# A change to a kernel

A Trainium2 kernel in raw Bass. Each change is traced through the code before it is run; then its result is given, and at the end why.

## The inputs

From the reference program:

~~~python
D_MODEL = 2048
BATCH = 1
SEQ = 128
DEPTH = 1
DEC_BATCH = 1
DEC_SEQ = 128
PAST_LEN = 128
GRID_W = 64
NA_HEADS = 8
HEAD_DIM = 128
NA_WIDTH = NA_HEADS * HEAD_DIM
FOURIER_GROUPS = 4
FOURIER_GROUP_DIM = 256
FOURIER_WIDTH = FOURIER_GROUPS * FOURIER_GROUP_DIM
WIN_ROWS_MAX = 8
WIN_COLS = 16
N_GROUPS = 4
EXPERTS_PER_GROUP = 4
N_EXPERTS = N_GROUPS * EXPERTS_PER_GROUP
TOP_K_FINE = 2
EXPERT_HIDDEN = 512
N_MOD = 6
IN_WIDTH = FOURIER_WIDTH + 3 * NA_WIDTH + 2 * D_MODEL
Q_BLOCK = 128
EPS = 1e-6
NEG_INF = -1e30
kernel_name = "hybrid_fnet_natten_hmoe_diffusion_step"
_drawn_inputs = setup_inputs
def setup_inputs(seed: int = 0) -> dict:
    key = jax.random.key(seed)
    ks = jax.random.split(key, 24)
    f32 = jnp.float32
    def nrm(k, shape, scale):
        return jax.random.normal(k, shape, f32) * scale
    cache_shape = (DEC_BATCH, DEPTH, PAST_LEN, NA_HEADS, HEAD_DIM)
    return {
        "x_prompt": nrm(ks[0], (BATCH, SEQ, D_MODEL), 1.0),
        "x_sample": nrm(ks[1], (DEC_BATCH, DEC_SEQ, D_MODEL), 1.0),
        "cache_k_ctx": nrm(ks[2], cache_shape, 1.0),
        "cache_v_ctx": nrm(ks[3], cache_shape, 1.0),
        "c": nrm(ks[4], (DEC_BATCH, D_MODEL), 1.0),
        "c_ctx": nrm(ks[5], (D_MODEL,), 1.0),
        "norm1_g": 1.0 + nrm(ks[6], (DEPTH, D_MODEL), 0.02),
        "norm2_g": 1.0 + nrm(ks[7], (DEPTH, D_MODEL), 0.02),
        "w_ada": nrm(ks[8], (DEPTH, D_MODEL, N_MOD * D_MODEL), 0.5 * D_MODEL ** -0.5),
        "b_ada": nrm(ks[9], (DEPTH, N_MOD * D_MODEL), 0.01),
        "w_in": nrm(ks[10], (DEPTH, D_MODEL, IN_WIDTH), D_MODEL ** -0.5),
        "b_in": nrm(ks[11], (DEPTH, IN_WIDTH), 0.01),
        "w_fourier": nrm(ks[12], (DEPTH, FOURIER_WIDTH, D_MODEL), FOURIER_WIDTH ** -0.5),
        "w_na_o": nrm(ks[13], (DEPTH, NA_WIDTH, D_MODEL), NA_WIDTH ** -0.5),
        "rpb": nrm(ks[14], (DEPTH, NA_HEADS, 2 * WIN_ROWS_MAX - 1, 2 * WIN_COLS - 1), 0.02),
        "w_out": nrm(ks[15], (DEPTH, D_MODEL, D_MODEL), D_MODEL ** -0.5),
        "w_router_group": nrm(ks[16], (DEPTH, D_MODEL, N_GROUPS), D_MODEL ** -0.5),
        "b_router_group": nrm(ks[17], (DEPTH, N_GROUPS), 0.01),
        "w_router_expert": nrm(ks[18], (DEPTH, D_MODEL, N_EXPERTS), D_MODEL ** -0.5),
        "b_router_expert": nrm(ks[19], (DEPTH, N_EXPERTS), 0.01),
        "w_exp_gate": nrm(ks[20], (DEPTH, N_EXPERTS, D_MODEL, EXPERT_HIDDEN), D_MODEL ** -0.5),
        "w_exp_up": nrm(ks[21], (DEPTH, N_EXPERTS, D_MODEL, EXPERT_HIDDEN), D_MODEL ** -0.5),
        "w_exp_down": nrm(ks[22], (DEPTH, N_EXPERTS, EXPERT_HIDDEN, D_MODEL), EXPERT_HIDDEN ** -0.5),
        "final_norm_g": 1.0 + nrm(ks[23], (D_MODEL,), 0.02),
    }
def setup_inputs(seed=0):
    import zlib
    import numpy as np
    out = dict(_drawn_inputs(seed))
    spreads = {}
    factors = {'cache_k_ctx': 2.994,
     'norm1_g': 2.919,
     'norm2_g': 6.919,
     'b_ada': 4.295,
     'b_in': 6.191,
     'rpb': 8.0,
     'b_router_group': 8.0,
     'b_router_expert': 8.0,
     'final_norm_g': 2.877}
    for name, (base, spread) in spreads.items():
        noise = np.random.default_rng([zlib.crc32(name.encode()), seed]).standard_normal(out[name].shape)
        drawn = base * np.exp(spread * noise) if base else spread * noise
        out[name] = __import__('jax').numpy.asarray(drawn.astype(out[name].dtype))
    for name, factor in factors.items():
        out[name] = (out[name] * factor).astype(out[name].dtype)
    return out
~~~

## The kernel

This version passes the check below. Parts that the changes do not touch are left out, as marked.

~~~python
from contextlib import ExitStack
import numpy as np
import concourse.bass as bass
from concourse import mybir
ALU = mybir.AluOpType
ACT = mybir.ActivationFunctionType
F32 = mybir.dt.float32
F32R = mybir.dt.float32r
X = mybir.AxisListType.X
P = 128
TOK = 128
NS = 2
D = 2048
KD = D // P
COL = 512
HEADS, HD = 8, 128
NA = HEADS * HD
FW, FG, FGD = 1024, 4, 256
KF = FW // P
GRID_W, ROWS, WIN = 64, 2, 16
NG, EPG, NE, EH = 4, 4, 16, 512
# ... lines 22 to 24 left out
LOAD_K, UNIT_K = 4, 2
RAW, AHEAD = 4, 4
ARAW = 4
MRAW = 11
# ... lines 29 to 33 left out
C_DFTN = C_ID + P
# ... lines 35 to 51 left out
def shape_constants():
# ... lines 53 to 62 left out
    col = np.arange(GRID_W)
# ... lines 64 to 72 left out
        for row in (GFIN_ROW, 16 + GFIN_ROW):
# ... lines 74 to 87 left out
        self.engine, self.sem, self.base, self.n = engine, sem, 0, 0
# ... lines 89 to 93 left out
def backbone_step(nc, x_prompt, x_sample, cache_k, cache_v, c, c_ctx, norm1_g, norm2_g, w_ada, b_ada,
                  w_in, b_in, w_fourier, w_na_o, rpb, w_out, w_rg, b_rg, w_re, b_re, w_gate, w_up,
                  w_down, final_g, constants, routing, y_prompt, y_sample, new_k, new_v):
    ada_v = w_ada.rearrange("l (p k) n -> p (l k) n", k=KD)
    in_v = w_in.rearrange("l (k p) n -> p (l k) n", p=P)
    fo_v = w_fourier.rearrange("l (k p) n -> p (l k) n", p=P)
    na_v = w_na_o.rearrange("l (k p) n -> p (l k) n", p=P)
    out_v = w_out.rearrange("l (k p) n -> p (l k) n", p=P)
    gate_v = w_gate.rearrange("l e (p k) n -> p (l e) (k n)", k=KD)
    up_v = w_up.rearrange("l e (p k) n -> p (l e) (k n)", k=KD)
# ... lines 104 to 108 left out
    x_v = [x_prompt.rearrange("a t n -> (a t) n"), x_sample.rearrange("a t n -> (a t) n")]
    y_v = [y_prompt.rearrange("a t n -> (a t) n"), y_sample.rearrange("a t n -> (a t) n")]
# ... lines 111 to 116 stand in the diff
            at[0] += size
            return at[0] - size
        def place(name, shape, offset, dt=F32):
            return nc.alloc_sbuf_tensor_at(name, shape, dt, offset=offset).ap()
        def own(name, shape, dt=F32):
            size = 4 * int(np.prod(shape[1:]))
            return place(name, shape, region((size + 31) // 32 * 32), dt)
        def sem(name):
            return ctx.enter_context(nc.semaphore(name))
        KB = 1024
# ... lines 127 to 133 left out
        raw = own("raw", [P, RAW, LOAD_K, COL])
        mraw = place("mraw", [P, 2 * RAW, LOAD_K * COL], M)
        A, F, B = region(32 * KB), region(32 * KB), region(16 * KB)
# ... lines 137 to 147 left out
        x1 = place("x1", [P, NS, D], F)
# ... lines 149 to 167 left out
        wr = place("wr", [P, KD, NG + NE], B + 14 * KB)
        rpbpad = place("rpbpad", [NR, P], B + 15 * KB + 512)
        fa = [place(f"fa{half}", [P, FG * NS, TOK], A + (4 + 16 * half) * KB) for half in range(2)]
        fsum = place("fsum", [P, 2 * NS, TOK], B + 12 * KB)
# ... lines 172 to 195 stand in the diff
        ub = [place("ub0", [P, 2, EPG * CAP], at[0]), place("ub1", [P, 2, EPG * CAP], C + 4 * (C_DFTN + 384))]
        modrow = own("modrow", [P, COL])
        ccol = own("ccol", [P, NS, KD])
        mod = own("mod", [P, 4, KD, NS])
        vecT = own("vecT", [P, 6, KD])
        rms = own("rms", [P, 16])
# ... lines 202 to 210 stand in the diff
        br = own("br", [P, NG + NE])
        lg = own("lg", [P, NS, NG + NE])
        cmp = place("cmp", [P, NS * 5, EPG, 2 * EPG], A + 24 * KB)
        rank = own("rank", [P, NS, NG + NE])
# ... lines 215 to 230 left out
        bank = [ctx.enter_context(nc.psum_tensor(f"bank{i}", [P, COL], F32)) for i in range(8)]
        ada_done = sem("ada_done")
        raw_landed = [sem(f"raw_landed{i}") for i in range(RAW)]
        raw_done = [sem(f"raw_done{i}") for i in range(RAW)]
        mraw_landed = [sem(f"mraw_landed{i}") for i in range(MRAW)]
        loads_used = sem("loads_used")
        part_landed = [sem(f"part_landed{i}") for i in range(8)]
# ... lines 238 to 243 stand in the diff
        pads_zero, cpad_ready = sem("pads_zero"), sem("cpad_ready")
        vecT_done, vecT_ready = sem("vecT_done"), sem("vecT_ready")
        squares_done, diag_ready, mod_ready = sem("squares_done"), sem("diag_ready"), sem("mod_ready")
# ... lines 247 to 251 left out
        chunk_read = sem("chunk_read")
        xT_ready = sem("xT_ready")
        dft1_done, dft1_act, dft1_dve = sem("dft1_done"), sem("dft1_act"), sem("dft1_dve")
        dft2_done, dft2_hi, dft2_lo = sem("dft2_done"), sem("dft2_hi"), sem("dft2_lo")
# ... lines 256 to 258 left out
        scores_done, scores_ready, exp_done, probs_ready = (
            sem("scores_done"), sem("scores_ready"), sem("exp_done"), sem("probs_ready"))
        prT_done, prT_ready, pv_done, o_hi_ready, o_ready = (
# ... lines 262 to 276 stand in the diff
        silu_ready, hid_ready = sem("silu_ready"), sem("hid_ready")
        routing_in, chosen_ready, rank_done, rounds_ready = (
# ... lines 279 to 287 left out
        gfin_done, ga2_done, y_ready, out_sent, kv_sent = (
            sem("gfin_done"), sem("ga2_done"), sem("y_ready"), sem("out_sent"), sem("kv_sent"))
        y_ready_act, x2_squared = sem("y_ready_act"), sem("x2_squared")
        dve_step, act_step = sem("dve_step"), sem("act_step")
        P0_CHUNKS, BLOCKS = 6, 4
        L_LOOP = P0_CHUNKS * (BLOCKS - 1)
        L_MAIN = 4 * P0_CHUNKS
        L_MERGE = L_MAIN + 4 * (8 - P0_CHUNKS)
        L_OUT = L_MERGE + 4 * 12
        L_ALL = L_OUT + 4 * 4
        A_SUPER = 32
        L_LAST_ADA = L_LOOP + 96 - A_SUPER
        LATE_ADA = 5
        PROJ_COLS = [FW, FW + NA, FW + 2 * NA, FW + COL, FW + NA + COL, FW + 2 * NA + COL, 0, COL]
        SHIFT1, SCALE1, GATE1, SHIFT2, SCALE2, GATE2 = range(6)
# ... lines 303 to 306 left out
        ADA_AT = [None] * A_SUPER + [n for n, kind in enumerate(ring_order) if kind == "ada"]
        DENSE_AT = [n for n, kind in enumerate(ring_order) if kind == "dense"]
# ... lines 309 to 315 left out
        def super_end(super_chunk):
            return L_LOOP + 16 * (super_chunk - GATE1) + 15 - ADA_LEAD
# ... lines 318 to 320 left out
        def chunk_of(l):
            if l < L_MAIN:
                return l % P0_CHUNKS, l // P0_CHUNKS, 4
            if l < L_MERGE:
                return P0_CHUNKS + (l - L_MAIN) // 4, (l - L_MAIN) % 4, 4
            if l < L_OUT:
                i, w = (l - L_MERGE) // 12, (l - L_MERGE) % 12
                if w < 8:
                    return 8 + 4 * i + w // 4, w % 4, 4
                return 10 + 4 * i + (w - 8) // 2, w % 2, 2
            return 24 + (l - L_OUT) // 4, (l - L_OUT) % 4, 4
        def banks_of(chunk):
            pair = (chunk + 1) % 2
            return 2 * pair, 2 * pair + 1
# ... lines 335 to 344 stand in the diff
        def gate_up_unit(i, q, up):
            n = 2 * q + up
# ... lines 347 to 355 left out
        def landed_value(r, n):
            return r * (16 * uses(n % MRAW, LOADS - LAST_PIECES)) + 16 * (n // MRAW) + 16
        def used_value(r, n):
            return r * LOADS + n + 1
# ... lines 360 to 373 stand in the diff
                    sp.wait_ge(ada_done, n - ARAW + 1)
# ... lines 375 to 414 stand in the diff
            def slot_free(r, n):
                if n >= MRAW:
                    sp.wait_ge(loads_used, used_value(r, n - MRAW))
                else:
                    sp.wait_ge(loads_used, used_value(r - 1, LOADS - MRAW + (n - LOADS) % MRAW))
                sp.sem_inc(slots_freed, 1)
            def gate_up_loads(r, i, q, up):
                for x in range(PAIR):
                    n = 2 * gate_up_unit(i, q, up) + x
                    slot_free(r, n)
                    expert_load(n, (gate_v, up_v)[up], i * PAIR + x, q * LOAD_K * COL)
# ... lines 426 to 431 left out
            def last_down_loads(r):
                for q in range(D // COL):
                    for half in range(2):
                        n = 2 * down_unit(PAIRS - 1, q) + half
                        slot_free(r, n)
                        for x in range(PAIR):
# ... lines 438 to 461 stand in the diff
                first_gate_up_load(MRAW)
                for up in range(2):
                    gate_up_loads(r, 0, 3, up)
                for i in range(1, PAIRS):
                    for q in range(2):
                        for up in range(2):
                            gate_up_loads(r, i, q, up)
                    down_loads(r, i - 1)
                    for q in (2, 3):
# ... lines 471 to 482 stand in the diff
                sp.wait_ge(y_ready, s + 1)
                sp.dma_start(y_v[s][:, 2 * COL:4 * COL], x1[:, s, 2 * COL:4 * COL]).then_inc(out_sent, 16)
            sp.wait_ge(out_sent, 16 * NS * 2)
            sp.wait_ge(kv_sent, 32)
        @block.gpsimd
        def _(pool):
# ... lines 489 to 512 left out
            def load_bin(n):
                chunk = n if n < 8 else 8 + 4 * ((n - 8) // 2) + n % 2
                before = n - 2 if n < 10 else chunk - 4
                read = before + 1 if before < P0_CHUNKS else reads(before)
                col = PROJ_COLS[n] if n < 8 else FW + 3 * NA + n % 2 * D + (n - 8) // 2 * COL
                if n >= 2:
                    pool.wait_ge(chunk_read, read)
                pool.dma_start(bin_[:, n % 2], b_in[0, col:col + COL].partition_broadcast(P)).then_inc(bin_landed[n % 2], 16)
            def load_cached_head(h):
                if h >= 4:
                    pool.wait_ge(pv_done, h - 3)
# ... lines 524 to 532 stand in the diff
            pool.wait_ge(h_ready, 2)
# ... lines 534 to 546 left out
            pool.wait_ge(chunk_read, reads(5))
            for n, dst in enumerate((new_k, new_v)):
                pool.dma_start(dst.rearrange("a l t h d -> (a l t) (h d)"),
                               uqkv[:, 0, FW + (1 + n) * NA:FW + (2 + n) * NA]).then_inc(kv_sent, 16)
            load_cached_head(4)
            load_cached_head(5)
            load_cached_head(6)
# ... lines 554 to 563 stand in the diff
            pool.wait_ge(shift_out, 32)
            pool.dma_start(shp[:, 0:NS], shift_rows.rearrange("s (p k) -> p s k", k=KD)).then_inc(shift_in, 16)
            pool.dma_start(shp[:, NS:NS + 1], b_ada[0:1, 3 * D:4 * D].rearrange("a (p k) -> p a k", k=KD)).then_inc(shift_in, 16)
            pool.wait_ge(o_ready, HEADS)
            nc.gpsimd.memset(brow[:], 0.0).then_inc(rows_zero, 1)
# ... lines 569 to 589 stand in the diff
        def _(pe):
# ... lines 591 to 601 left out
            def ada_super(a):
                n = ADA_AT[a]
                super_chunk, k = GATE1 + (a - A_SUPER) // KD, (a - A_SUPER) % KD
# ... lines 605 to 614 left out
            def unit(l, half):
                chunk, quad, quads = chunk_of(l)
# ... lines 617 to 631 left out
            def banks_free(l):
                chunk, quad, _ = chunk_of(l)
# ... lines 634 to 718 left out
            def probs_values(h):
                pe.wait_ge(prT_ready, h + 1)
                at = FW + 2 * NA + h * HD
# ... lines 722 to 751 left out
            def merged_transposes(i):
# ... lines 753 to 755 left out
                else:
                    pe.wait_ge(m_ready, 2 * i)
                for s in range(NS):
# ... lines 759 to 761 left out
                    last.then_inc(mT_done, 1)
            def broadcast(n, s, rows, out):
# ... lines 764 to 786 stand in the diff
                last.then_inc(x1T_done, 1)
            def router(n, s):
                if n == 0:
                    pe.wait_ge(chunk_read, reads(26))
                    pe.wait_ge(gw_ready, 1)
                pe.wait_ge(x1T_ready, 2 * n + s + 1)
# ... lines 793 to 801 left out
            for l in range(L_LOOP, L_ALL):
# ... lines 803 to 828 left out
                if l > L_MERGE + 12 and l <= L_OUT + 1 and (l - L_MERGE) % 12 == 1:
# ... lines 830 to 839 stand in the diff
                if l > L_OUT and l % 4 == 0:
                    x1_transposes((l - L_OUT) // 4 - 1, 0)
                if l == L_ALL - 3:
# ... lines 843 to 849 stand in the diff
                        transpose_probs(h)
# ... lines 851 to 872 left out
            nc.tensor.matmul(bank[0][:, 2 * NE:4 * NE], ones, both, start=True, stop=True).then_inc(rank_done, 1)
            for a in (94, 95):
                ada_super(a)
            R = round_count(pe)
# ... lines 877 to 888 stand in the diff
                        k = 2 * f + kk
# ... lines 890 to 973 left out
                def down_quarter(n):
# ... lines 975 to 978 left out
                    for k in range(KE):
# ... lines 980 to 983 left out
                        for x in range(PAIR):
                            at = (2 * x + k % 2) * COL
# ... lines 986 to 990 left out
                def scatter(i, n):
# ... lines 992 to 1003 left out
                                                    start=part == 0, stop=part == 1)
# ... lines 1005 to 1011 stand in the diff
                slot_rows(0)
# ... lines 1013 to 1083 left out
        def _(act):
# ... lines 1085 to 1195 left out
            def dft_high(o):
                hh, gp = o % 2, o // 2
                act.wait_ge(dft2_sum, 4 * o + 4)
                nc.scalar.activation(f_hi[:, 4 * gp + hh:4 * gp + hh + 3:2],
                                     fsum[:].rearrange("p (g s) t -> p g s t", g=2), ACT.Copy).then_inc(dft2_hi, 1)
            def sigmoid(n):
                act.wait_ge(chunk_read, reads(8 + 4 * (n // 2) + n % 2))
                g = (ma, mb)[n % 2]
                nc.scalar.activation(g[:], g[:], ACT.Sigmoid).then_inc(gate_sig, 1)
            def merged_high(i):
                for s in range(NS):
# ... lines 1207 to 1219 stand in the diff
                ins = nc.scalar.activation(sqs[:], x1[:, s, n * COL:(n + 1) * COL], ACT.Square,
                                           accum_out=smx[:, NS * n + s:NS * n + s + 1])
                step.mark(ins)
            def x1_transposed(n, s):
                act.wait_ge(x1T_done, 2 * n + s + 1)
# ... lines 1225 to 1232 left out
            for l in range(L_LOOP, L_ALL):
# ... lines 1234 to 1248 left out
                if l > L_MERGE + 12 and l <= L_OUT + 1 and (l - L_MERGE) % 12 == 1:
                    merged_high((l - L_MERGE) // 12 - 1)
                if l == super_end(GATE1):
                    evac_gate1_rows()
                if l == super_end(SHIFT2):
# ... lines 1254 to 1261 stand in the diff
                if l > L_OUT and l % 4 == 0:
                    for s in range(NS):
                        x1_squares((l - L_OUT) // 4 - 1, s)
# ... lines 1265 to 1276 left out
                x1_squares(3, s)
                x1_transposed(3, s)
            step.settle()
            act.sem_inc(squares_done, 1)
            root(4, 2)
            for s in range(NS):
                token_high(3, s)
            act.wait_ge(rinv_ready, 1)
            step.mark(nc.scalar.activation(rr[:, 0], rms[:, 6:8], ACT.Copy))
            nc.scalar.activation(rr[:, 2], rms[:, 6:8], ACT.Copy, bias=1.0, scale=0.0)
# ... lines 1287 to 1389 left out
        def _(dve):
# ... lines 1391 to 1398 left out
            def chained(ins):
                step.mark(ins)
                step.settle()
# ... lines 1402 to 1451 left out
            def add_partial(l):
                chunk, quad, _ = chunk_of(l)
                col = PROJ_COLS[chunk]
# ... lines 1455 to 1459 left out
                for s, b in enumerate(banks_of(chunk)):
                    total = uqkv[:, s, col:col + COL]
                    ins = v.tensor_tensor(total, bank[b][:], total if quad else bin_[:, chunk % 2], ALU.add)
                ins.then_inc(chunk_read, 1)
            def read_chunk(chunk):
# ... lines 1465 to 1468 left out
                if chunk < 8:
                    dve.wait_ge(bin_landed[chunk % 2], 16 * (chunk // 2) + 16)
                    col = PROJ_COLS[chunk]
                    for s, b in ((0, b0), (1, b1)):
                        ins = v.tensor_tensor(uqkv[:, s, col:col + COL], bank[b][:], bin_[:, chunk % 2], ALU.add)
                    ins.then_inc(chunk_read, 1)
                elif chunk < 24:
                    i, kind = (chunk - 8) // 4, (chunk - 8) % 4
                    g = (ma, mb, mb, ma)[kind]
                    if kind < 2:
# ... lines 1479 to 1482 left out
                        for s, b in ((0, b0), (1, b1)):
                            ins = v.tensor_tensor(g[:, s], bank[b][:], bin_[:, n % 2], ALU.add)
                        ins.then_inc(chunk_read, 1)
                    else:
                        dve.wait_ge(gate_sig, 2 * i + (2 if kind == 2 else 1))
                        for s, b in ((0, b0), (1, b1)):
                            ins = v.tensor_tensor(g[:, s], g[:, s], bank[b][:], ALU.mult)
                        ins.then_inc(chunk_read, 1)
                        if kind == 3:
                            dve.wait_ge(chunk_read, reads(chunk))
# ... lines 1493 to 1516 stand in the diff
                for s in range(NS):
                    dve.wait_ge(t_hi_ready, 2 * n + s + 1)
                    v.tensor_tensor(permuted(t_lo, s, n), yt[:, s].rearrange("p (q k) -> p k q", k=KD),
                                    permuted(t_hi, s, n).bitcast(F32), ALU.subtract).then_inc(t_ready, 1)
            def split_rows(rows, rows_r, hi):
                chained(v.tensor_copy(hi, rows))
                v.scalar_tensor_tensor(out=rows_r, in0=hi.bitcast(F32), scalar=cst_all[:, C_LOW:C_LOW + 1], in1=rows,
# ... lines 1524 to 1529 stand in the diff
                for s in range(NS):
                    ins = v.tensor_tensor(shw[:, s], wr[:], mod[:, 2, :, s].unsqueeze(2).to_broadcast([P, KD, NG + NE]), ALU.mult)
                chained(ins)
                for s in range(NS):
# ... lines 1534 to 1543 stand in the diff
                chained(v.tensor_tensor(shp[:, 0], shp[:, 0], shp[:, NS], ALU.add))
# ... lines 1545 to 1630 left out
            for l in range(L_LOOP, L_ALL + 1):
# ... lines 1632 to 1635 left out
                elif l > L_MAIN:
                    chunk, quad, quads = chunk_of(l - 1)
# ... lines 1638 to 1660 left out
                if l == super_end(SCALE2) + 3:
                    evac_modT(1)
                    dve.wait_ge(modT_evac, 2)
# ... lines 1664 to 1677 stand in the diff
                    low(2 * l + AHEAD)
                    low(2 * l + 1 + AHEAD)
            dve.wait_ge(squares_done, 2)
# ... lines 1681 to 1683 left out
            for s in range(NS):
                dve.wait_ge(route_done, s + 1)
                ins = v.scalar_tensor_tensor(out=lg[:, s], in0=bank[2 + s][:, 0:NG + NE], scalar=rms[:, 6 + s:7 + s],
# ... lines 1687 to 1718 left out
            def build_pick(e, count):
                for s in range(NS):
                    ins = v.tensor_tensor(pick[:, s, e:e + count],
# ... lines 1722 to 1725 left out
            n = ADA_AT[95]
# ... lines 1727 to 1733 stand in the diff
                    dve.wait_ge(gather_done, r * 32 + 8 * g + f + 1)
                    dve.wait_ge(rbi_ready, r * 4 + g + 1)
                    out = xg[:, 2 * f:2 * f + 2]
                    v.tensor_tensor(out, source[:].rearrange("p (k c) -> p k c", k=2),
                                    rbi[:, 0:1].to_broadcast([P, 2, EPG * CAP]), ALU.mult).then_inc(xg_scaled, 1)
# ... lines 1739 to 1872 left out
        args.append(nc.dram_tensor(name, a.shape, F32, kind="ExternalInput").ap())
# ... lines 1874 to 1878 left out
~~~

## The check

Each version is built for the chip and then run in the instruction-level simulator with its race detector on. The run must end, and the outputs must be finite and agree with the reference within bounds. A version can fail by a data race, a semaphore race, a deadlock, NaN or inf, wrong values, a read of memory that it has not written, or a refusal by the build. The simulator fills memory that was never written with NaN and refuses most reads of bytes that still belong to an earlier tile.

## Change 1, to the kernel above

~~~diff
--- before.py
+++ after.py
@@ -111,6 +111,8 @@
     NR = HEADS * 3
     skew = nc.dram_tensor("bias_rows", [GRID_W, NR, P], F32, kind="Internal")
     shift_rows = nc.dram_tensor("shift_rows", [NS, D], F32, kind="Internal").ap()
+    gate_rows = nc.dram_tensor("gate_rows", [NS, D], F32, kind="Internal").ap()
+    norm_rows = nc.dram_tensor("norm_rows", [NS, D], F32, kind="Internal").ap()
     with ExitStack() as ctx:
         at = [SCRATCH + 128]
         def region(size):
@@ -172,24 +174,23 @@
         fodd = place("fodd", [P, 2 * NS, TOK - COS], A + 8 * KB)
         pick = place("pick", [P, NS, NE, CAP], B, F32R)
         pickT = place("pickT", [P, PAIRS, NS, TOK], B + 8 * KB, F32R)
-        gab = place("gab", [P, 2, NS, COL], B)
-        t2 = place("t2", [P, NS, COL], B + 8 * KB)
+        gab = place("gab", [P, NS, COL], B)
+        sqs = place("sqs", [P, COL], B + 4 * KB)
+        nrb = place("nrb", [P, NS, COL], B + 8 * KB)
         yt = place("yt", [P, NS, COL], B + 12 * KB)
-        low_b = place("low_b", [P, COL], B, F32R)
         brow = place("brow", [P, 2, COL], B + 8 * KB)
+        gbrow = place("gbrow", [P, COL], B + 12 * KB)
         low_b12 = place("low_b12", [P, COL], B + 12 * KB, F32R)
         shw = place("shw", [P, NS, KD, NG + NE], B + 8 * KB)
         prT = place("prT", [P, 3, TOK], at[0] + 4 * COL)
-        garow_r = place("garow_r", [P, NS, COL], at[0], F32R)
+        garow_r = place("garow_r", [P, COL], at[0] + 4 * COL, F32R)
         rbi = place("rbi", [P, 2, EPG * CAP], at[0])
         garow = own("garow", [P, NS, COL])
         G = at[0]
         bias = own("bias", [P, HEADS, ROWS, GRID_W])
         bin_ = own("bin", [P, 2, COL])
         mraw_g = place("mraw_g", [P, LOAD_K * COL], G)
-        grow = place("grow", [P, COL], G)
-        grow_r = place("grow_r", [P, COL], G, F32R)
-        sqs = place("sqs", [P, COL], G + 4 * KB)
+        gw = place("gw", [P, NS, KD, NG + NE], G + 8 * KB)
         C = region((4 * C_ALL + 31) // 32 * 32)
         cst_all = place("cst_all", [P, C_ALL], C)
         cst_route = place("cst_route", [P, R_ALL], C + 4 * C_DFTN)
@@ -202,9 +203,8 @@
         selb_r = place("selb_r", [P, (NS + 1) * P], at[0], F32R)
         diag = place("diag", [P, NS, P], region(4 * (NS + 1) * P))
         mraw_x = own("mraw_x", [P, LOAD_K * COL])
-        gw = place("gw", [P, NS, KD, NG + NE], at[0])
-        cpad = place("cpad", [P, KD, 32], at[0] + 3 * KB)
         mraw_y = own("mraw_y", [P, LOAD_K * COL])
+        cpad = own("cpad", [P, KD, 32])
         shsum = own("shsum", [P, NS, NG + NE])
         lgc = own("lgc", [P, NS, NG + NE])
         shp = own("shp", [P, 4, KD])
@@ -238,6 +238,7 @@
         hi_ready, unit_used = sem("hi_ready"), sem("unit_used")
         slots_freed = sem("slots_freed")
         bias_row_in, bias2_row_in, garow_ready = sem("bias_row_in"), sem("bias2_row_in"), sem("garow_ready")
+        mod_row_ready, mod_row_out, nrb_in = sem("mod_row_ready"), sem("mod_row_out"), sem("nrb_in")
         consts_in, cond_in, x_in, rows_in, router_in = (
             sem("consts_in"), sem("cond_in"), sem("x_in"), sem("rows_in"), sem("router_in"))
         rpb_staged, bias_in = sem("rpb_staged"), sem("bias_in")
@@ -262,15 +263,14 @@
             sem("prT_done"), sem("prT_ready"), sem("pv_done"), sem("o_hi_ready"), sem("o_ready"))
         gate_sig, merged_ready = sem("gate_sig"), sem("merged_ready")
         mT_done, m_hi_ready, m_ready = sem("mT_done"), sem("m_hi_ready"), sem("m_ready")
-        x1_in, gate_rows_done, gab_ready, x1_ready = (
-            sem("x1_in"), sem("gate_rows_done"), sem("gab_ready"), sem("x1_ready"))
+        x1_in, gab_in, x1_ready = sem("x1_in"), sem("gab_in"), sem("x1_ready")
         route_done, rr_ready = sem("route_done"), sem("rr_ready")
         rows_zero, norm_rows_in, rows_split, sel_ready = (
             sem("rows_zero"), sem("norm_rows_in"), sem("rows_split"), sem("sel_ready"))
         shift_out, shift_in, shsum_ready, shw_done, gw_ready = (
             sem("shift_out"), sem("shift_in"), sem("shsum_ready"), sem("shw_done"), sem("gw_ready"))
-        x1T_done, x1T_ready, norm_rows_done, yt_ready, t_hi_ready, t_ready = (
-            sem("x1T_done"), sem("x1T_ready"), sem("norm_rows_done"), sem("yt_ready"), sem("t_hi_ready"), sem("t_ready"))
+        x1T_done, x1T_ready, yt_ready, t_hi_ready, t_ready = (
+            sem("x1T_done"), sem("x1T_ready"), sem("yt_ready"), sem("t_hi_ready"), sem("t_ready"))
         rinv_ready = sem("rinv_ready")
         rbi_done, rbi_ready, u_ready, xg_scaled = sem("rbi_done"), sem("rbi_ready"), sem("u_ready"), sem("xg_scaled")
         comb_step, exp_arg, exp_ready = sem("comb_step"), sem("exp_arg"), sem("exp_ready")
@@ -335,10 +335,12 @@
         def reads(chunk):
             return chunk + 1 + 3 * P0_CHUNKS
         def x1T_bank(n, s):
-            return 1 if n == 3 and s else 6
+            return 4 + (2 * n + s) % 3
         HEAD_AT = [L_LOOP + i for i in (3, 5, 6, 8, 10, 11, 13, 15)]
         DFT_AT = HEAD_AT[7] + 2
         SHIFT_AT = max(DFT_AT + 6, super_end(SHIFT2) + 2)
+        ROUTER_AT = L_MERGE + 45
+        SP_DENSE = L_OUT + RAW
         COMB_STEPS = 13
         LOADS = NE * 12
         LAST_PIECES = 8
@@ -360,14 +362,34 @@
         def round_count(engine):
             engine.wait_ge(rounds_ready, 1)
             return engine.value_load(rounds[0:1, 0:1], min_val=1, max_val=NS * TOK // CAP)
+        def slot_released(queue, n):
+            if n >= RAW:
+                queue.wait_ge(raw_done[n % RAW], 8 * (n // RAW))
+        def ada_super_load(queue, a):
+            n = ADA_AT[a]
+            super_chunk, k = GATE1 + (a - A_SUPER) // KD, (a - A_SUPER) % KD
+            slot_released(queue, n)
+            queue.dma_start(raw[:, n % RAW].rearrange("p (a k) n -> p a (k n)", a=1),
+                            ada_v[:, k:k + 1, super_chunk * D:(super_chunk + 1) * D]).then_inc(raw_landed[n % RAW], 16)
+        def dense_load(queue, l):
+            n = DENSE_AT[l]
+            chunk, quad, _ = chunk_of(l)
+            if l < L_MERGE:
+                view, col = in_v, PROJ_COLS[chunk]
+            elif l < L_OUT:
+                i, kind = (chunk - 8) // 4, (chunk - 8) % 4
+                view = (in_v, in_v, na_v, fo_v)[kind]
+                col = i * COL + (FW + 3 * NA, FW + 3 * NA + D, 0, 0)[kind]
+            else:
+                view, col = out_v, (chunk - 24) * COL
+            slot_released(queue, n)
+            queue.dma_start(raw[:, n % RAW], view[:, LOAD_K * quad:LOAD_K * quad + LOAD_K, col:col + COL]
+                            ).then_inc(raw_landed[n % RAW], 16)
         block = ctx.enter_context(nc.Block())
         @block.sync
         def _(sp):
             for s in range(NS):
                 sp.dma_start(x0[:, s], x_v[s]).then_inc(x_in, 16)
-            def slot_released(n):
-                if n >= RAW:
-                    sp.wait_ge(raw_done[n % RAW], 8 * (n // RAW))
             def ada_block_load(b, j):
                 n = 8 * b + j
                 if n >= ARAW:
@@ -375,40 +397,19 @@
                 for m in (SHIFT1, SCALE1):
                     sp.dma_start(araw[:, n % ARAW, 2 * m:2 * m + 2],
                                  ada_v[:, 2 * j:2 * j + 2, m * D + b * COL:m * D + (b + 1) * COL]).then_inc(part_landed[n % ARAW], 16)
-            def ada_super_load(a):
-                n = ADA_AT[a]
-                super_chunk, k = GATE1 + (a - A_SUPER) // KD, (a - A_SUPER) % KD
-                slot_released(n)
-                sp.dma_start(raw[:, n % RAW].rearrange("p (a k) n -> p a (k n)", a=1),
-                             ada_v[:, k:k + 1, super_chunk * D:(super_chunk + 1) * D]).then_inc(raw_landed[n % RAW], 16)
-            def dense_load(l):
-                n = DENSE_AT[l]
-                chunk, quad, _ = chunk_of(l)
-                if l < L_MERGE:
-                    view, col = in_v, PROJ_COLS[chunk]
-                elif l < L_OUT:
-                    i, kind = (chunk - 8) // 4, (chunk - 8) % 4
-                    view = (in_v, in_v, na_v, fo_v)[kind]
-                    col = i * COL + (FW + 3 * NA, FW + 3 * NA + D, 0, 0)[kind]
-                else:
-                    view, col = out_v, (chunk - 24) * COL
-                slot_released(n)
-                sp.dma_start(raw[:, n % RAW], view[:, LOAD_K * quad:LOAD_K * quad + LOAD_K, col:col + COL]
-                             ).then_inc(raw_landed[n % RAW], 16)
             for j in range(8):
                 ada_block_load(0, j)
-            dense_load(0)
+            dense_load(sp, 0)
             for b in range(1, BLOCKS):
                 for i in range(P0_CHUNKS):
                     if i < 4:
                         ada_block_load(b, 2 * i)
                         ada_block_load(b, 2 * i + 1)
-                    dense_load(P0_CHUNKS * (b - 1) + i + 1)
-            for l in range(L_LOOP, L_ALL):
+                    dense_load(sp, P0_CHUNKS * (b - 1) + i + 1)
+            for l in range(L_LOOP, SP_DENSE - 1):
                 if l < L_LAST_ADA - LATE_ADA:
-                    ada_super_load(A_SUPER + l - L_LOOP)
-                if l + 1 < L_ALL:
-                    dense_load(l + 1)
+                    ada_super_load(sp, A_SUPER + l - L_LOOP)
+                dense_load(sp, l + 1)
             def expert_load(n, view, row, col):
                 sp.dma_start(slab(n % MRAW).rearrange("p (a m) -> p a m", a=1),
                              view[:, row:row + 1, col:col + D]).then_inc(mraw_landed[n % MRAW], 16)
@@ -438,24 +439,21 @@
                             row = ((PAIRS - 1) * PAIR + x) * KE + 2 * half
                             sp.dma_start(slab(n % MRAW)[:, 2 * x * COL:(2 * x + 2) * COL].rearrange("p (k m) -> p k m", k=2),
                                          down_v[:, row:row + 2, q * COL:(q + 1) * COL]).then_inc(part_landed[2 * q + half], 16)
-            expert_load(2 * RAW + 1, gate_v, 1, 2 * LOAD_K * COL)
-            for a in range(96 - LATE_ADA, 95):
-                ada_super_load(a)
-            for n in (0, 2, 1, 3):
-                sp.wait_ge(unit_used, 2 * L_ALL - 2 + n % 2 * 2)
-                expert_load(n, (gate_v, up_v)[n // 2], n % 2, 0)
-            ada_super_load(95)
             rounds_end = sp.alloc_register("rounds_end")
             sp.reg_mov(rounds_end, 1)
             with sp.Fori(0, rounds_end) as r:
                 def first_gate_up_load(n):
                     expert_load(n, (gate_v, up_v)[n // 2 % 2], n % 2, n // 4 * LOAD_K * COL)
-                sp.wait_ge(squares_done, 2)
+                first_gate_up_load(2 * RAW + 1)
+                first_gate_up_load(2 * RAW + 2)
+                sp.wait_ge(scores_ready, HEADS)
                 first_gate_up_load(2 * RAW)
+                for n in (0, 2, 1, 3):
+                    sp.wait_ge(unit_used, 2 * L_ALL - 2 + n % 2 * 2)
+                    first_gate_up_load(n)
                 for n in range(RAW):
                     sp.wait_ge(raw_done[n], 8 * (RING_LOADS // RAW))
                     first_gate_up_load(RAW + n)
-                first_gate_up_load(2 * RAW + 2)
                 sp.wait_ge(rounds_ready, 1)
                 sp.reg_load(rounds_end, rounds[0:1, 0:1])
                 slot_free(r, MRAW)
@@ -471,12 +469,8 @@
                         for up in range(2):
                             gate_up_loads(r, i, q, up)
                 last_down_loads(r)
-                for up in range(2):
-                    gate_up_loads(r + 1, 0, 0, up)
-                for n in range(RAW, MRAW):
+                for n in range(MRAW):
                     slot_free(r + 1, n)
-                    if n == 2 * RAW + 1:
-                        expert_load(n, gate_v, 1, 2 * LOAD_K * COL)
             sp.wait_ge(y_ready_act, 1)
             sp.dma_start(y_v[0][:, 0:2 * COL], x1[:, 0, 0:2 * COL]).then_inc(out_sent, 16)
             for s in range(NS):
@@ -524,9 +518,27 @@
                 pool.dma_start(cst[:, h % 4, 0:1], kc_v[:, h:h + 1, :]).then_inc(ctx_landed[h % 4], 16)
                 pool.dma_start(cst[:, h % 4, 1:2], vc_v[:, h:h + 1, :]).then_inc(ctx_landed[h % 4], 16)
             def gate1_bias_row():
-                pool.wait_ge(garow_ready, 1)
-                for row in (NS, 16 + NS):
-                    pool.dma_start(garow[row:P:32, 0], b_ada[0, 2 * D:3 * D].rearrange("(j c) -> j c", j=4)).then_inc(bias_row_in, 16)
+                pool.wait_ge(dft2_lo, 4)
+                nc.gpsimd.memset(gbrow[:], 0.0).then_inc(rows_zero, 1)
+                pool.wait_ge(rows_zero, 1)
+                for row in range(NS):
+                    pool.dma_start(gbrow[row:P:32], b_ada[0, 2 * D:3 * D].rearrange("(j c) -> j c", j=4)).then_inc(bias_row_in, 16)
+            def fetch_gate_rows(n):
+                if n == 0:
+                    pool.wait_ge(mod_row_out, 32)
+                    pool.wait_ge(mT_done, 8)
+                else:
+                    pool.wait_ge(x1_ready, 2 * n)
+                for s in range(NS):
+                    pool.dma_start(gab[:, s], gate_rows[s, n * COL:(n + 1) * COL].partition_broadcast(P)).then_inc(gab_in, 16)
+            def fetch_norm_rows(n):
+                if n == 0:
+                    pool.wait_ge(mod_row_out, 64)
+                    pool.wait_ge(shsum_ready, 1)
+                else:
+                    pool.wait_ge(yt_ready, 2 * n)
+                for s in range(NS):
+                    pool.dma_start(nrb[:, s], norm_rows[s, n * COL:(n + 1) * COL].partition_broadcast(P)).then_inc(nrb_in, 16)
             pool.wait_ge(xT_ready, 5)
             load_bin(0)
             load_bin(1)
@@ -554,10 +566,13 @@
             pool.dma_start(cst_all[:, C_DFTN:C_MASK], constants[:, C_DFTN:C_MASK]).then_inc(consts_in, 16)
             load_bin(8)
             load_cached_head(7)
-            gate1_bias_row()
             load_bin(9)
             load_bin(10)
             load_bin(11)
+            gate1_bias_row()
+            pool.wait_ge(mod_row_ready, 1)
+            for s in range(NS):
+                pool.dma_start(gate_rows.rearrange("s (j c) -> s j c", j=4)[s], garow[s:P:32, 0]).then_inc(mod_row_out, 16)
             pool.wait_ge(modrow_ready, BLOCKS + 1)
             pool.dma_start(shift_rows.rearrange("s (j c) -> s j c", j=4)[0], modrow[0:P:32]).then_inc(shift_out, 16)
             pool.dma_start(shift_rows.rearrange("s (j c) -> s j c", j=4)[1], modrow[1:P:32]).then_inc(shift_out, 16)
@@ -569,21 +584,28 @@
             nc.gpsimd.memset(garow[:, 1], 0.0).then_inc(rows_zero, 1)
             pool.dma_start(wr[:, :, 0:NG], rg_v).then_inc(router_in, 16)
             pool.dma_start(wr[:, :, NG:], re_v).then_inc(router_in, 16)
-            pool.wait_ge(rows_zero, 2)
+            pool.wait_ge(rows_zero, 3)
             for row in (NS, 16 + NS):
                 pool.dma_start(garow[row:P:32, 1], b_ada[0, 5 * D:6 * D].rearrange("(j c) -> j c", j=4)).then_inc(bias2_row_in, 16)
             for row in (GFIN_ROW, 16 + GFIN_ROW):
                 pool.dma_start(garow[row:P:32, 1], final_g.rearrange("(j c) -> j c", j=4)).then_inc(bias2_row_in, 16)
-            for row in (0, 1, 16, 17):
+            for row in range(NS):
                 for n, src in enumerate((b_ada[0, 4 * D:5 * D], norm2_g[0])):
                     pool.dma_start(brow[row:P:32, n], src.rearrange("(j c) -> j c", j=4)).then_inc(norm_rows_in, 16)
             pool.wait_ge(dft2_done, 4)
             pool.dma_start(cst_route[:], routing).then_inc(routing_in, 16)
             for n in range(12, 16):
                 load_bin(n)
+            pool.wait_ge(mod_row_ready, 2)
+            for s in range(NS):
+                pool.dma_start(norm_rows.rearrange("s (j c) -> s j c", j=4)[s], brow[s:P:32, 0]).then_inc(mod_row_out, 16)
             pool.wait_ge(unit_used, 2 * L_OUT)
             for s in range(NS):
                 pool.dma_start(x1[:, s], x_v[s]).then_inc(x1_in, 16)
+            for n in range(D // COL):
+                fetch_gate_rows(n)
+                fetch_norm_rows(n)
+            ada_super_load(pool, 95)
             pool.wait_ge(routing_in, 16)
             pool.wait_ge(rpb_staged, 16 * HEADS + 16)
         @block.tensor
@@ -764,23 +786,10 @@
                 pe.wait_ge(sel_ready, 1)
                 return nc.tensor.matmul(out[:], selb_r[32 * n:32 * n + 32, s * P:(s + 1) * P], rows[32 * n:32 * n + 32],
                                         start=True, stop=True)
-            def gate_rows(n):
-                pe.wait_ge(m_ready, 8)
-                pe.wait_ge(yt_ready, 2 * n)
-                pe.wait_ge(rows_split, 1)
-                for s in range(NS):
-                    last = broadcast(n, s, garow_r[:, 0], bank[4 + s])
-                last.then_inc(gate_rows_done, 1)
-            def norm_rows(n):
-                pe.wait_ge(gab_ready, n + 1)
-                pe.wait_ge(rows_split, 2)
-                for s in range(NS):
-                    last = broadcast(n, s, grow_r, bank[4 + s])
-                last.then_inc(norm_rows_done, 1)
             def x1_transposes(n, s):
                 pe.wait_ge(x1_ready, 2 * n + s + 1)
-                if n + s and n + s < 4:
-                    pe.wait_ge(x1T_ready, 2 * n + s)
+                if 2 * n + s >= 3:
+                    pe.wait_ge(x1T_ready, 2 * n + s - 2)
                 for j in range(4):
                     k = 4 * n + j
                     last = nc.tensor.transpose(bank[x1T_bank(n, s)][:, j * P:(j + 1) * P], x1[:, s, k * P:(k + 1) * P], ident)
@@ -830,10 +839,6 @@
                     merged_transposes((l - L_MERGE) // 12 - 1)
                 if l >= L_OUT + 4 and l % 4 == 2:
                     x1_transposes((l - L_OUT) // 4 - 1, 1)
-                if l >= L_OUT and l % 4 == 2:
-                    gate_rows((l - L_OUT) // 4)
-                if l >= L_OUT and l % 4 == 3:
-                    norm_rows((l - L_OUT) // 4)
                 unit(l, 1)
                 for a in supers_at(l)[1:]:
                     ada_super(a)
@@ -843,7 +848,7 @@
                     router(0, 1)
                 if l == L_ALL - 2:
                     router(1, 1)
-                if l == super_end(SCALE2) + 8:
+                if l == ROUTER_AT + 2:
                     shift_logits()
                 for h in range(HEADS):
                     if l == HEAD_AT[h] + 2:
@@ -877,12 +882,12 @@
             with pe.Fori(0, R) as r:
                 def ga2_rows(n):
                     if n == 0:
-                        pe.wait_ge(rows_split, 3)
+                        pe.wait_ge(rows_split, 1)
                         pe.wait_ge(pickT_ready, r * 4 + 4)
                     if n >= 2:
                         pe.wait_ge(ga2_ready, r * 4 + n - 1)
                     for s in range(NS):
-                        last = broadcast(n, s, garow_r[:, 1], bank[4 + 2 * (n % 2) + s])
+                        last = broadcast(n, s, garow_r, bank[4 + 2 * (n % 2) + s])
                     last.then_inc(ga2_done, 1)
                 def gather(g, f, out):
                     for kk in range(2):
@@ -1005,7 +1010,7 @@
                     last.then_inc(scatter_done, 1)
                 def final_row(n):
                     pe.wait_ge(d_ready, r * 32 + 4 * PAIRS - 4 + n + 1)
-                    broadcast(n, NS, garow_r[:, 1], bank[n]).then_inc(gfin_done, 1)
+                    broadcast(n, NS, garow_r, bank[n]).then_inc(gfin_done, 1)
                 pe.wait_ge(pick_ready, r * 2 + 1)
                 pe.wait_ge(t_ready, 8)
                 pe.wait_ge(rr_ready, 1)
@@ -1207,13 +1212,6 @@
                     act.wait_ge(mT_done, i * 2 + s + 1)
                     nc.scalar.activation(m_hi[:, 4 * i:4 * i + 4, s], bank[4 + s][:].rearrange("p (k t) -> p k t", k=4),
                                          ACT.Copy).then_inc(m_hi_ready, 1)
-            def gate_rows(n):
-                act.wait_ge(gate_rows_done, n + 1)
-                if n >= 2:
-                    act.wait_ge(x1_ready, 2 * n - 2)
-                for s in range(NS):
-                    ins = nc.scalar.activation(gab[:, n % 2, s], bank[4 + s][:], ACT.Copy)
-                ins.then_inc(gab_ready, 1)
             def x1_squares(n, s):
                 act.wait_ge(x1_ready, 2 * n + s + 1)
                 step.settle()
@@ -1254,8 +1252,10 @@
                     evac_mod_rows(SHIFT2, 0)
                 if l == super_end(SCALE2):
                     evac_mod_rows(SCALE2, 1)
-                if l >= L_OUT and l % 4 == 2:
-                    gate_rows((l - L_OUT) // 4)
+                if l >= L_OUT and l + RAW < L_ALL:
+                    dense_load(act, l + RAW)
+                if L_ALL <= l + RAW < L_ALL + LATE_ADA:
+                    ada_super_load(act, 96 - LATE_ADA + l + RAW - L_ALL)
                 if 2 * l + AHEAD < 2 * L_ALL:
                     high(2 * l + AHEAD)
                     high(2 * l + 1 + AHEAD)
@@ -1493,24 +1493,24 @@
                             v.tensor_tensor(ma[:], ma[:], mb[:], ALU.add).then_inc(merged_ready, 1)
                 else:
                     n = chunk - 24
-                    dve.wait_ge(gab_ready, n + 1)
+                    dve.wait_ge(gab_in, 32 * n + 32)
                     if n == 0:
                         dve.wait_ge(x1_in, 32)
                     for s, b in ((0, b0), (1, b1)):
-                        ins = v.tensor_tensor(t2[:, s], gab[:, n % 2, s], bank[b][:], ALU.mult)
+                        ins = v.tensor_tensor(gab[:, s], gab[:, s], bank[b][:], ALU.mult)
                         step.mark(ins)
                         step.settle()
                         if s == 1:
                             dve.sem_inc(chunk_read, 1)
                         xs = x1[:, s, n * COL:(n + 1) * COL]
-                        v.tensor_tensor(xs, xs, t2[:, s], ALU.add).then_inc(x1_ready, 1)
-                    dve.wait_ge(norm_rows_done, n + 1)
+                        v.tensor_tensor(xs, xs, gab[:, s], ALU.add).then_inc(x1_ready, 1)
+                    dve.wait_ge(nrb_in, 32 * n + 32)
                     for s in range(NS):
                         dve.wait_ge(x1_ready, 2 * n + s + 1)
                         if n:
                             dve.wait_ge(t_hi_ready, 2 * n)
                             dve.wait_ge(t_ready, 2 * n)
-                        v.tensor_tensor(yt[:, s], x1[:, s, n * COL:(n + 1) * COL], bank[4 + s][:], ALU.mult).then_inc(yt_ready, 1)
+                        v.tensor_tensor(yt[:, s], x1[:, s, n * COL:(n + 1) * COL], nrb[:, s], ALU.mult).then_inc(yt_ready, 1)
             def permuted(x, s, n):
                 return x[:, s].rearrange("p (k q) -> p k q", k=KD)[:, :, 32 * n:32 * n + 32]
             def token_low(n):
@@ -1524,6 +1524,7 @@
                                        op0=ALU.mult, op1=ALU.add).then_inc(rows_split, 1)
             def router_weights():
                 dve.wait_ge(router_in, 64)
+                dve.wait_ge(mod_row_out, 64)
                 for s in range(NS):
                     ins = v.tensor_tensor(gw[:, s], wr[:], mod[:, 3, :, s].unsqueeze(2).to_broadcast([P, KD, NG + NE]), ALU.mult)
                 ins.then_inc(gw_ready, 1)
@@ -1534,10 +1535,14 @@
                     ins = v.tensor_reduce(shsum[:, s], shw[:, s].rearrange("p k n -> p n k"), X, ALU.add)
                 ins.then_inc(shsum_ready, 1)
             def norm_row():
-                dve.wait_ge(norm_rows_in, 16 * 8)
-                chained(v.tensor_tensor(grow[:], modrow[:], brow[:, 0], ALU.add))
-                chained(v.scalar_tensor_tensor(out=grow[:], in0=grow[:], scalar=1.0, in1=brow[:, 1], op0=ALU.add, op1=ALU.mult))
-                split_rows(grow[:], grow_r[:], low_b12[:])
+                dve.wait_ge(norm_rows_in, 16 * 4)
+                chained(v.tensor_tensor(brow[:, 0], modrow[:], brow[:, 0], ALU.add))
+                v.scalar_tensor_tensor(out=brow[:, 0], in0=brow[:, 0], scalar=1.0, in1=brow[:, 1], op0=ALU.add, op1=ALU.mult
+                                       ).then_inc(mod_row_ready, 1)
+            def gate_row():
+                dve.wait_ge(bias_row_in, 32)
+                dve.wait_ge(garow_ready, 1)
+                v.tensor_tensor(garow[:, 0], garow[:, 0], gbrow[:], ALU.add).then_inc(mod_row_ready, 1)
             def shift_columns():
                 dve.wait_ge(shift_in, 32)
                 chained(v.tensor_tensor(shp[:, 1], shp[:, 1], shp[:, 0], ALU.subtract))
@@ -1664,14 +1669,13 @@
                     finish_mods(2, 3, 5)
                     norm_row()
                 if l == super_end(SCALE2) + 5:
+                    shift_columns()
+                if l == ROUTER_AT:
                     router_weights()
-                if l == super_end(SCALE2) + 7:
-                    shift_columns()
-                if l == super_end(SCALE2) + 9:
+                if l == ROUTER_AT + 4:
                     logit_constants()
-                if l == L_MERGE + 2:
-                    dve.wait_ge(bias_row_in, 32)
-                    split_rows(garow[:, 0], garow_r[:, 0], low_b[:])
+                if l == L_MERGE + 14:
+                    gate_row()
                 if L_OUT + 4 <= l < L_ALL and l % 4 == 2:
                     token_low((l - L_OUT) // 4 - 1)
                 if 2 * l + AHEAD < 2 * L_ALL:
@@ -1727,7 +1731,7 @@
             dve.wait_ge(raw_done[n % RAW], 8 * (n // RAW) + 8)
             dve.wait_ge(bias2_row_in, 64)
             chained(v.tensor_tensor(garow[:, 1], garow[:, 1], bank[7][:], ALU.add))
-            split_rows(garow[:, 1], garow_r[:, 1], low_b12[:])
+            split_rows(garow[:, 1], garow_r, low_b12[:])
             R = round_count(dve)
             with dve.Fori(0, R) as r:
                 def evac_gather(g, f, source):
~~~

### Trace

1. Hunks in order.
- DRAM `gate_rows`, `norm_rows` are added.
- `gab` shrinks to 4 KB at B; `sqs` goes to B+4K, `nrb` to B+8K, `gbrow` to B+12K; `t2`, `low_b`, `grow`, `grow_r` go; `garow_r` keeps one row; `gw` moves to G+8K.
- `cpad` gets its own bytes, leaving `mraw_y` alone.
- Semaphores `mod_row_ready`, `mod_row_out`, `nrb_in`, `gab_in` are added.
- `x1T_bank` rotates banks 4, 5, 6; `ROUTER_AT`, `SP_DENSE` appear.
- Ring load helpers take a queue; SP stops at dense 83, ACT issues the rest and ada 91 to 94, Pool ada 95.
- The expert preloads move inside the SP loop.
- Pool gets `gbrow`, row write-outs and row fetches.
- PE and ACT lose the broadcast rows; DVE gets `gate_row`, a changed `norm_row`, and reads `gab` and `nrb`.

2. Numbers: L_LOOP=18, L_MAIN=24, L_MERGE=32, L_OUT=80, L_ALL=96, L_LAST_ADA=82, ROUTER_AT=77, SP_DENSE=84.

3. Is every ring load issued once? SP runs l=18..82: dense up to 83, ada for l<77, so a=32..90. ACT at l=80..91 issues dense 84..95; at l=92..95 it issues a=91..94. Pool issues 95. The set is complete and disjoint.

4. Can ACT block itself? `dense_load(act, 84)` at l=80 waits for the load four places earlier, dense 80 if the tail of the ring is all dense. Its halves 160, 161 were converted at l=78 (`2*l+AHEAD`), before the wait, on ACT and DVE alike. At l=92, ada 91 waits on dense 92, converted at l=90. No cycle is visible, though `ring_order` is left out. `raw_landed` increments from two queues stay separate because each load waits `raw_done` of the previous tenant, whose readers waited for its landing.

5. `mod_row_out` reaches 64 from two gate and two norm DMAs, and Pool waits only for 32 before reading `gate_rows`, with norm DMAs already issued. Could norm increments meet that wait? Pool first waits `unit_used` 2*L_OUT. Halves 158, 159 belong to l=79, and DVE makes them at l=77 (2*77+4=158), after `router_weights` in that same iteration, which did `dve.wait_ge(mod_row_out, 64)`. All four DMAs have therefore landed before Pool passes `unit_used`. Closed by that chain.

6. `gate_row` at DVE l=46 needs `bias_row_in` 32. Pool reaches it after `load_bin(11)`, which waits for chunk 9, read at DVE l=40, and `dft2_lo` 4, given at l=41. ACT's `fsum` read precedes the low part, so `gbrow` (B+12K to B+14K) lands on finished bytes and stops where `wr` begins. The memset covers all partitions and `rows_zero` 1 orders it before the DMAs; the later wait is 3 for three memsets. DVE next needs bias 10 at about l=48, issued before. No cycle.

7. Values: rows 32j+s of `garow` and `modrow` hold sample s, columns j*512 on. Bias is now placed on rows 0 and 1 instead of a separate selected row, added in fp32, and rows s:P:32 go out as `(j c)`. For norm, (mod+b+1)*g is computed on the same rows; 2 rows by 2 sources give 4 DMAs, matching 16*4. The arithmetic agrees with the old broadcast without its split.

8. `brow` (B+8K) is overwritten by `shw` in `router_weights`; the added wait 64 covers the outgoing read. `nrb` then overwrites `shw` after `shsum_ready`, which follows the reduction. `load_bin(15)` needs chunk 17, read at l=64, and `norm_row` runs before 77, so Pool can reach the norm DMA in time.

9. Row fetches: `gab_in` 32n+32, with fetch n after `x1_ready` 2n; the last read of `gab` is the instruction that increments it. `nrb` likewise uses `yt_ready` 2n. n=0: waits `mT_done` 8 (PE at l=81) against DVE use at l=84. n=1: `x1_ready` 2. n=3: `x1_ready` 6, total 128. Never two generations in flight. The in-place product in `gab` is settled before the add.

10. `sqs` at B+4K: first written after `x1_ready` 1, so merging is over. `pick` reuses B after DVE's wait for `squares_done` 2, which ACT gives after settling.

11. `x1T_bank`: indices 0..7 give 4,5,6,4,5,6,4,5. Index 3 waits `x1T_ready` 1, index 7 waits 5 (index 4, bank 5). Banks 4 and 5 at index 0: chunk 24 must consume the last merged block before `x1_ready` 1, so its evacuation is over. `ga2_rows` comes after the router has waited for `x1T_ready` 8. The bank used by `shift_logits` at l=79 is left out.

12. Slot 8, `mraw_g`, covers `bias` and `bin_`. `scores_ready` 8 covers only `bias`; is `bin_` still read? Its last read is chunk 21 (l=72..75) at DVE l=76. SP has already passed dense 83, which waits on dense 79, converted by DVE at l=77. Closed. Slots 9 and 10 have no other visible tenant now. In later rounds all 11 slots were freed at the loop bottom, and each is loaded once at the top: the per-round counts of `mraw_landed` and `slots_freed` stay the same.

13. `garow_r` at at[0]+2048 is the address of the old second row, so `split_rows` remains in place as before; only one `rows_split` is left, and PE waits 1.

14. `gw` at G+8K: `bias` 4 KB plus `bin_` 4 KB put G+8K exactly at C, so 2560 bytes cover constant columns 0..639. The offsets of the early constants, `C_ID` among them, are left out. If they are DFT tables finished long before l=77, nothing is lost. `cpad` adds 2 KB; the total cannot be formed.

15. `shift_columns` moves ahead of `router_weights`; its printed lines touch only `shp`. `logit_constants` at l=81 follows PE's `shift_logits` at 79, which follows the sum at 77. No wait is reversed.

16. No printed line yields a fault. The riskiest new access is Pool's read of `gate_rows` behind a wait of 32 on a semaphore shared by four DMAs; `router_weights` waiting 64 before halves 158 and 159 closes it. The hidden layout under `gw` remains the main doubt. The forecast is a pass.

Verdict before the run: it passes the check (chance of passing: 77 in 100).

### Result

The version read memory that it had not written, or went out of bounds.

~~~text
RuntimeError: Attempt to read data for sbuf tensor cst_route_112 (id: 69) accessed memory that's potentially conflicting with
  - gw_110 (line 122, 
~~~

## Trying a fix

The message is cut after `gw_110`; it says a read of `cst_route` meets bytes that `gw` took. Step 14 has the arithmetic: `gw` at G+8K starts at C and takes 2560 bytes, constant columns 0 to 639. `cst_route` starts at C + 4*C_DFTN, so C_DFTN lies likely below 640. Pool loads `cst_route` after `dft2_done` 4; DVE writes `gw` later, at l=77, and the rank work reads the table after that. The moved `gw` line is the fault. `gw` needs 2560 bytes from l=77 until the last router matmul. Its old bytes, the head of `mraw_y`, add nothing to the space, but the slot 10 load must then again follow the `raw_done` waits. A second slip: Pool's wait for `mod_row_out` 32 leaves uncounted norm increments ordered neither after it nor after the gate increments; it must be 64.

~~~diff
--- before.py
+++ after.py
@@ -191,5 +191,4 @@
         bin_ = own("bin", [P, 2, COL])
         mraw_g = place("mraw_g", [P, LOAD_K * COL], G)
-        gw = place("gw", [P, NS, KD, NG + NE], G + 8 * KB)
         C = region((4 * C_ALL + 31) // 32 * 32)
         cst_all = place("cst_all", [P, C_ALL], C)
@@ -204,4 +203,5 @@
         diag = place("diag", [P, NS, P], region(4 * (NS + 1) * P))
         mraw_x = own("mraw_x", [P, LOAD_K * COL])
+        gw = place("gw", [P, NS, KD, NG + NE], at[0])
         mraw_y = own("mraw_y", [P, LOAD_K * COL])
         cpad = own("cpad", [P, KD, 32])
@@ -446,5 +446,4 @@
                     expert_load(n, (gate_v, up_v)[n // 2 % 2], n % 2, n // 4 * LOAD_K * COL)
                 first_gate_up_load(2 * RAW + 1)
-                first_gate_up_load(2 * RAW + 2)
                 sp.wait_ge(scores_ready, HEADS)
                 first_gate_up_load(2 * RAW)
@@ -455,4 +454,5 @@
                     sp.wait_ge(raw_done[n], 8 * (RING_LOADS // RAW))
                     first_gate_up_load(RAW + n)
+                first_gate_up_load(2 * RAW + 2)
                 sp.wait_ge(rounds_ready, 1)
                 sp.reg_load(rounds_end, rounds[0:1, 0:1])
@@ -526,5 +526,5 @@
             def fetch_gate_rows(n):
                 if n == 0:
-                    pool.wait_ge(mod_row_out, 32)
+                    pool.wait_ge(mod_row_out, 64)
                     pool.wait_ge(mT_done, 8)
                 else:
~~~

`gw` leaves the constants and no region grows. PE runs the rank matmul, which needs the routed logits, before `ada_super(95)`, so the last `raw_done` wait puts the slot 10 load behind every read of `gw`. Each slot is still preloaded once a round. The wait for 64 adds no cycle, since `router_weights` already holds 64 before halves 158 and 159. Left as risks are hidden tenants of the early slot 9 and the bank of `shift_logits`; a pass is likelier. Chance of passing: 76 in 100.

The patched version stopped with an error in the simulator.

~~~text
RuntimeError: Attempt to update semaphore #104 raw_landed3 in software dma but it must start at 0 and instead its value is 624
~~~

### A second try, on top of the first

The first patch fell short. No `cst_route` read is refused up to the new stop, and a second fault, hidden by the first, shows. A DMA issued by Pool is a software DMA, and its semaphore must be 0 at its first such use; the Trainium skill's page on DMA bandwidth and descriptors says the same. `raw_landed3` holds 624, that is 39 landings of 16 from SP and ACT, when Pool issues load 4*39+3 = 159 through `ada_super_load(pool, 95)`, a line of the change. The load must come from a hardware queue. ACT could stall there before work that PE needs ahead of ada 91. SP, which issued this load before, has no work in its loop that PE needs for ada 91. Pool's other new DMAs use semaphores of their own: `bias_row_in`, `mod_row_out`, `gab_in`, `nrb_in`.

~~~diff
--- before.py
+++ after.py
@@ -440,4 +440,5 @@
                             sp.dma_start(slab(n % MRAW)[:, 2 * x * COL:(2 * x + 2) * COL].rearrange("p (k m) -> p k m", k=2),
                                          down_v[:, row:row + 2, q * COL:(q + 1) * COL]).then_inc(part_landed[2 * q + half], 16)
+            ada_super_load(sp, 95)
             rounds_end = sp.alloc_register("rounds_end")
             sp.reg_mov(rounds_end, 1)
@@ -606,5 +607,4 @@
                 fetch_gate_rows(n)
                 fetch_norm_rows(n)
-            ada_super_load(pool, 95)
             pool.wait_ge(routing_in, 16)
             pool.wait_ge(rpb_staged, 16 * HEADS + 16)
~~~

Every DMA on `raw_landed` now comes from SP or ACT, and the 39 landings show that mix at work. Load 159 is still issued once, behind `raw_done` of load 155. SP holds back the expert preloads until then, but PE needs no expert weights before ada 91, so no cycle forms. The count that frees slot 10 is unchanged. What remains is a later fault in the rounds that neither run reached, such as a hidden tenant of slots 8 or 9. Chance of passing: 80 in 100.

The patched version passed the check.

The pass confirms the combination: `gw` off the constants, and load 159 taken from Pool; it was not run on a chip. The patch cures both. It gives up Pool's share of the ring and early preloads: slot 10 follows the last `raw_done` waits, and SP issues every other expert preload of the first round only after its wait for the release of load 155. "It must be 64" is false: `router_weights` and `unit_used` already order all four DMAs before Pool's wait. "The load must come from a hardware queue" is too strict: a DMA from Pool with a semaphore of its own, still 0, would also meet the rule, if the readers of load 159 waited on it. The skill page's rule is a dedicated semaphore that is 0 at its first DMA use; that the check applies it at Pool's first use of a semaphore already counted up comes from the message. PE's ada 91 order was guessed at left-out lines.

## Why change 1 failed

The deciding rule for `gw` is in the code and the message: two live tensors may not share bytes. Before the change `gw` lay at the head of `mraw_y`, and SP loaded slot 10 only after its waits on `raw_done`, so neither the constants nor a preload met it.

On a chip the store would really replace the routing constants, so the harm is real by the code's addresses (not run).

The second rule is that of the software queue: a semaphore must be 0 when a DMA from Pool first uses it. Before the change SP alone issued the ring loads. ACT may share `raw_landed` with SP, as its queue is a hardware one; Pool may not join them late.

The trace in hindsight. Step 14 went wrong. It computed that `gw` covers "constant columns 0..639", then wrote "If they are DFT tables finished long before l=77, nothing is lost", and step 16 turned that condition into a pass. The assumption was that the low columns were dead.

The printed names argue against it: `C_DFTN = C_ID + P` puts an identity block in front of the DFT tables, and both the Pool load `cst_all[:, C_DFTN:C_MASK]` and `cst_route` start only at `C_DFTN`. So the columns below it look kept, and those from it hold routing data after `pool.dma_start(cst_route[:], routing)`. Step 14 never set `gw` against `cst_route`.

Given the message, the whole 128-column block at `C_ID` lies under `gw` too; whether `ident` reads it is not printed.

Steps 3 and 4 counted the ring loads and ordered their landings, but did not ask which kind of queue each came from, so "Pool issues 95" went through. Step 4 speaks of `raw_landed` increments "from two queues", but with Pool there are three. Step 16's "No printed line yields a fault" is therefore false: the line `ada_super_load(pool, 95)` is printed, and so is the increment of `raw_landed` in that helper. Steps 5, 9 and 11 recount correctly; step 5 also shows that Pool's wait for 32 was already safe.

To carry over. When a `place` offset is moved, add the sizes of the neighbouring `own` regions to find which region it really falls in, then compare its byte span and lifetime with every alias placed there, including data loaded late such as `cst_route`. When a DMA is moved to another queue, check also that its semaphore suits that queue: one for Pool must be 0 at its first use there.
